# A change to a kernel

A Trainium2 kernel in raw Bass. Each change is traced through the code before it is run; then its result is given, and at the end why.

## The inputs

From the reference program:

~~~python
D_MODEL = 1024
BATCH = 1
SEQ = 512
DEPTH = 1
CHUNK = 64
N_META = 16
EPS = 1e-6
POOL_WIDTH = 512
POOL_GROUPS = 4
POOL_GROUP_DIM = POOL_WIDTH // POOL_GROUPS
POOL_WINDOWS = (2, 4, 8, 16)
GLA_HEADS = 4
GLA_DK = 64
GLA_DV = 128
GLA_KEY = GLA_HEADS * GLA_DK
GLA_VAL = GLA_HEADS * GLA_DV
GLA_GATE_RANK = 16
GLA_TAU = 16.0
D_FF = 4 * D_MODEL
IN_SIZES = (POOL_WIDTH, GLA_KEY, GLA_KEY, GLA_VAL, GLA_VAL, GLA_GATE_RANK, D_MODEL, D_MODEL)
N_IN = sum(IN_SIZES)
IN_SPLITS = [int(s) for s in np.cumsum(IN_SIZES)[:-1]]
MEM_LEN = 256
D_MIX = D_MODEL
D_RWKV = D_MIX // 2
D_CONV = D_MIX - D_RWKV
RWKV_HEAD = 64
RWKV_HEADS = D_RWKV // RWKV_HEAD
CONV_WIDTH = 31
DECAY_LORA = 64
AAA_LORA = 64
MV_LORA = 32
GATE_LORA = 128
XA_HEADS = 4
XA_HEAD_DIM = D_MODEL // XA_HEADS
D_FF_2 = -(-8 * D_MODEL // (3 * 256)) * 256
RMS_EPS = 1e-6
LN_EPS = 1e-5
GN_EPS = 64e-5
DECAY_SCALE = math.exp(-0.5)
N_RWKV_COLS = 3 * D_RWKV + DECAY_LORA + AAA_LORA + GATE_LORA
def setup_inputs(seed=0):
    out = dict(first_inputs(seed))
    for name, value in second_inputs(seed + 1).items():
        if name != "x":
            out[name + "_2"] = value
    return out
def setup_inputs(seed=0):
    import zlib
    import numpy as np
    out = dict(_drawn_inputs(seed))
    spreads = {}
    factors = {'b_gate': 3.307, 'gla_norm': 2.672, 'conv_ln_b_2': 4.667, 'k_k_2': 5.777, 'lnx_b_2': 5.768}
    for name, (base, spread) in spreads.items():
        noise = np.random.default_rng([zlib.crc32(name.encode()), seed]).standard_normal(out[name].shape)
        drawn = base * np.exp(spread * noise) if base else spread * noise
        out[name] = __import__('jax').numpy.asarray(drawn.astype(out[name].dtype))
    for name, factor in factors.items():
        out[name] = (out[name] * factor).astype(out[name].dtype)
    return out
~~~

## The kernel

This version passes the check below. Parts that the changes do not touch are left out, as marked.

~~~python
import concourse.bass as bass
from concourse import mybir
from contextlib import ExitStack
import math
P = 128
UNIT = 2048
DECAY = math.exp(-0.5)
CSH = 26
LAST = {1: 30, 2: 30, 3: 30 - CSH}
PFIRST = 3
TURNS_2 = """
aaaallaaasasxaxxXaXaaxXxXsxxxXnnnnXsXXlnsyyyyYnnYnyYnnnnnnYYnnnnsnnyyyYlYnlYnnnnnnsnnlnnsnnnnwtnltttwt
# ... lines 13 to 17 left out
c.ggccp.ch.hphcgpg.cghcp.cg.p.gc.hpgmggcpcph.cpphgpc.gpchp.ppimhmipmchciicfgimipimpfcmcccmcggmipfifp
# ... lines 19 to 48 left out
def unit_list():
# ... lines 50 to 52 left out
    def pair(tag, w, c0, n, nk=8, r0=0):
        for i in range(n):
            t(tag, w, r0, nk, (c0 + 256 * i, c0 + 256 * i + 128))
# ... lines 56 to 98 left out
    def up(self, sem, key, by=1):
        self.total[sem] = self.total.get(sem, 0) + by
        self.value[key] = (sem, self.total[sem])
        return self.handle(sem), by
# ... lines 103 to 108 left out
class Dry:
# ... lines 110 to 112 left out
    tensor_tensor_scan = tensor_reduce = copy_predicated = tensor_copy = memset = reciprocal = op
    dma_start = then_inc = wait_ge = op
class Eng:
    def __init__(self, raw, letter, book, value):
        self.raw, self.letter, self.book, self.value, self.seen = raw, letter, book, value, {}
    def wait_ge(self, *keys):
        for key in keys:
# ... lines 120 to 122 left out
            if n > self.seen.get(sem, 0):
                self.seen[sem] = n
                self.raw.wait_ge(self.book.handle(sem), n)
    def up(self, *key):
        stage = key[1] if key[0] == "mm" else key[0]
        return self.book.up(self.letter + "_" + stage.split(".")[0], key)
    def landed(self, sem, *key):
        return self.book.up("d_" + sem, key, 16)
    def mm(self, out_, l, x, start=True, stop=True):
        return self.raw.matmul(out_, l, x, start=start, stop=stop)
    def tr(self, out_, in_, idn):
        return self.raw.transpose(out_, in_, idn)
    def act(self, out_, in_, fn, scale=1.0, bias=0.0):
        return self.raw.activation(out_, in_, fn, bias=bias, scale=scale)
    def cp(self, out_, in_, scale=1.0):
        return self.raw.activation(out_, in_, mybir.ActivationFunctionType.Copy, scale=scale)
    def tt(self, out_, a, b, o):
        return self.raw.tensor_tensor(out_, a, b, o)
    def ts(self, out_, a, s1, o1, s2=None, o2=None):
        if o2 is None:
            return self.raw.tensor_scalar(out_, a, s1, None, o1)
        return self.raw.tensor_scalar(out_, a, s1, s2, o1, o2)
    def stt(self, out_, a, s, b, o1, o2):
        return self.raw.scalar_tensor_tensor(out=out_, in0=a, scalar=s, in1=b, op0=o1, op1=o2)
    def dma(self, dst, src):
        return self.raw.dma_start(dst, src)
class Plan:
    def __init__(self):
        self.steps, self.bank, self.before = [], {}, {}
# ... lines 152 to 273 left out
def schedule():
# ... lines 275 to 281 left out
    def bg_gla():
# ... lines 283 to 297 left out
        for lv in range(7):
# ... lines 299 to 309 left out
            for tp in range(2):
                for par in range(2):
                    pl.take("M", "gla.sc", lv, 2 * tp + par)
                put("gla.score", lv, tp)
                for par in range(2):
                    pl.rel("M", "gla.sc", lv, 2 * tp + par)
# ... lines 316 to 387 left out
        K = ("t.a" if h else "t.a_m", 2 + j)
# ... lines 389 to 571 left out
    def bg_prep():
        for hp in range(4):
# ... lines 574 to 587 left out
            put("prep.kk", hp)
# ... lines 589 to 973 left out
def program(nc, wstream, vecs, cf, cu, xT, metaT, memT, pmix, gup, wau, gupg, out, x2s, kvs):
# ... lines 975 to 979 left out
    with ctx:
        def sb(name, shape, dt=f32):
            return ctx.enter_context(nc.sbuf_tensor(name, shape, dt))
        raw = [sb(f"raw{i}", [P, UNIT]) for i in range(2)]
# ... lines 984 to 1036 left out
        def mask4(name):
            return mask(name).unsqueeze(1).to_broadcast([P, 4, 128])
# ... lines 1039 to 1046 left out
        def v4(x):
            return x.rearrange("p (a b) -> p a b", b=128)
        def c64(x):
            return x.rearrange("p (a b) -> p a b", b=64)
        def ps(*key):
            return banks[pl.bank[key]]
# ... lines 1053 to 1096 left out
        SC = [F(62 + z) for z in range(4)]
# ... lines 1098 to 1112 left out
        def mem_hl(k):
            ks = slice((k % 2) * 256, (k % 2) * 256 + 256)
            return R(4 + k // 2)[:, ks], R(k // 2)[:, ks]
        def mem2_hl(k):
            ks = slice((k % 2) * 256, (k % 2) * 256 + 256)
# ... lines 1118 to 1144 left out
        CHUNKS = [(a, slice(64 * par, 64 * par + 64), slice(128 * a + 64 * par, 128 * a + 64 * par + 64),
                   slice(64 * a, 64 * a + 64)) for a in range(4) for par in range(2)]
        sg, at, TC, TD, kkv, kp, Pp, nB = F(38), F(39), F(65), F(66), F(67), F(69), F(0), F(1)
        Y1, M2, ND, SS = F(8), F(9), F(19), F(20)
        STAT = {
# ... lines 1150 to 1245 left out
        def tensor(e):
            def dense(n, j, b, k, x, N, done=None, c0=0):
                _, _, _, nk, _, w, _ = UNITS[n]
                b = b[0:w, c0:c0 + N]
# ... lines 1250 to 1258 left out
            def mm(n, j, i, half):
                tag, nk = UNITS[n][0], UNITS[n][3]
                K = ("t." + tag, i)
                if half == 0:
                    e.wait_ge(freed(*K))
                for k in range(nk // 2) if half == 0 else range(nk // 2, nk):
                    dense(n, j, ps(*K), k, operand(tag, i, k), 256 if tag == "km" else 512, K)
# ... lines 1266 to 1291 left out
                xh, xl = xw(k)
                parts_ = ((WH, xh, [("w.hi", n, c), ("in.xh", k), ("in.msh",)]), (WH, xl, [("in.x", k), ("in.ms",)]),
                          (WL, xh, [("w.lo", n, c)]))
                for i, (w, x, keys) in enumerate(parts_):
                    e.wait_ge(*keys)
                    for j in range(2):
                        for h in range(2):
                            K = ("t." + UNITS[n][0] + ("" if h else "_m"), i0 + j)
                            if k == 0 and i == 0:
                                e.wait_ge(freed(*K))
                            a = (2 * k + j) * 128
                            t = e.mm(ps(*K)[:, 0:264], w[n % 2][:, a:a + 128], x[:, 264 * h:264 * h + 264],
                                     start=(k == 0 and i == 0), stop=(k == 7 and i == 2))
                            if k == 7 and i == 2:
                                t.then_inc(*e.up("mm", *K))
            def kt(n, j, i, k):
                K = ("t." + UNITS[n][0], i)
                if k == 0:
                    e.wait_ge(freed(*K))
                dense(n, j, ps(*K), k, operand(UNITS[n][0], i, k), 512, K)
            def ko(n, i0, k):
                tag = UNITS[n][0]
                for j in range(2):
                    K = ("t." + tag, i0 + j)
                    if k == 0:
                        e.wait_ge(freed(*K))
                    dense(n, j, ps(*K), k, operand(tag, i0 + j, k), 256 if tag == "km" else 512, K)
            def rows(n, i, name, k0=0, k1=8):
                K = ("t." + UNITS[n][0], n, i)
                b = ps(*K)
                w = 16 if name == "m" else 128
                t0 = 0 if name == "m" else 128 * i
                if k0 == 0:
                    e.wait_ge(freed(*K))
                for k in range(k0, k1):
                    rh, rl = WH[n % 2][:, k * 256:k * 256 + 256], WL[n % 2][:, k * 256:k * 256 + 256]
                    if name == "m":
                        xh, xl = [x[:, 0:16] for x in xw(k)]
                        key = ("in.ms",)
                    else:
                        xh, xl, key = operand(UNITS[n][0], i, k)
                        xh, xl = xh[:, t0:t0 + w], xl[:, t0:t0 + w]
                    e.wait_ge(("w.lo", n, k // 4), key)
                    e.mm(b[0:w, 0:256], xh, rh, start=(k == 0), stop=False)
                    e.mm(b[0:w, 0:256], xh, rl, start=False, stop=False)
                    t = e.mm(b[0:w, 0:256], xl, rh, start=False, stop=(k == 7))
                if k1 == 8:
                    t.then_inc(*e.up("mm", *K))
            def cols(s):
                acc, tmps, _, rows_, m, _, _, _ = STAT[s]
                b = ps(s + ".c")
                e.wait_ge(freed(s + ".c"), acc_end(s), ("in.cf",))
                for i in range(nt_of(s)):
                    c = slice(i * 128, i * 128 + rows_)
                    t = e.mm(b[0:rows_, i:i + 1], acc[:, c], mat(m)[:, 0:1], stop=s not in LATE)
                    if s in LATE:
                        e.wait_ge((s + ".sq", 7))
                        t = e.mm(b[0:rows_, i:i + 1], tmps[7 % len(tmps)][:, c], mat(m)[:, 0:1], start=False)
                t.then_inc(*e.up("mm", s + ".c"))
            def spread(s):
                n = STAT[s][3]
                b, o = ps(s + ".s"), tn_of(s)
                e.wait_ge(freed(s + ".s"), (s + ".rt",))
                for i in range(nt_of(s)):
                    t = e.mm(b[:, i * 128:i * 128 + n], o[:, i:i + 1].to_broadcast([n, 128]), ident[0:n, 0:n])
                t.then_inc(*e.up("mm", s + ".s"))
            def idle(m):
                e.wait_ge(freed("idle"))
                for i in range(m):
                    e.mm(ps("idle")[:, 0:256], WH[0][:, 0:128], half(R(32), 0))
            def gla_gate(i, h):
                n0, n1, _, _ = gate_parts(i, h)
                e.wait_ge(freed("gla.g", i, h), ("t.lr", 0), ("t.lr_m", 0), ("in.gu",))
                e.mm(ps("gla.g", i, h)[:, 0:n1 - n0], gup_sb[:, i * 128:(i + 1) * 128],
                     lrs[:, n0:n1]).then_inc(*e.up("mm", "gla.g", i, h))
            def gla_score(lv, tp):
                kk = [F(57 + i) if lv < 6 else k_ap(i)[:, 16:528] for i in range(2)]
                qq = [F(51 + i) if lv < 6 else F(27 + i) for i in range(2)]
                for par in range(2):
                    e.wait_ge(freed("gla.sc", lv, 2 * tp + par))
# ... lines 1372 to 1384 stand in the diff
                for tt in range(4):
                    t = e.tr(b[:, tt * 128:(tt + 1) * 128], F(57 + i)[:, tt * 128:(tt + 1) * 128], ident)
                t.then_inc(*e.up("mm", "gla.kt", i))
            def gla_turnm(i):
                e.wait_ge(freed("gla.kmt", i), ("gla.km", i))
                e.tr(ps("gla.kmt", i)[0:16, 0:128], sm[:, 32 + 16 * i:48 + 16 * i],
                     ident).then_inc(*e.up("mm", "gla.kmt", i))
            def gla_state0():
                b = ps("gla.s", 0)
                vn = pl.base["v"]
                e.wait_ge(freed("gla.s", 0), ("gla.kmt", 1), ("t.v", vn[1], 4))
                for i in range(2):
                    for hh in range(2):
                        h = 2 * i + hh
                        t = e.mm(b[hh * 64:hh * 64 + 64, i * 128:(i + 1) * 128], khm[:, h * 64:h * 64 + 64],
                                 vmeta[:, h * 128:(h + 1) * 128])
                t.then_inc(*e.up("mm", "gla.s", 0))
            def gla_state(c):
                b, s0 = ps("gla.s", c + 1), 64 * (c % 2)
                e.wait_ge(freed("gla.s", c + 1))
                for i in range(2):
                    for hh in range(2):
                        h = 2 * i + hh
                        t = e.mm(b[hh * 64:hh * 64 + 64, i * 128:(i + 1) * 128],
                                 F(59 + i)[s0:s0 + 64, (c // 2) * 128 + hh * 64:(c // 2) * 128 + hh * 64 + 64],
                                 F(29 + c // 2)[s0:s0 + 64, h * 128:(h + 1) * 128])
                t.then_inc(*e.up("mm", "gla.s", c + 1))
            def gla_out(i):
                for hh in range(2):
                    e.wait_ge(freed("gla.o", 2 * i + hh))
                e.wait_ge(("gla.sc", 6, 3), ("gla.s", 7), ("gla.s", 0), ("gla.qh", 1))
                for tt in range(4):
                    cs = slice(tt * 128, (tt + 1) * 128)
                    for hh in range(2):
                        h = 2 * i + hh
                        e.mm(ps("gla.o", h)[:, cs], F(29 + tt)[:, h * 128:(h + 1) * 128],
                             SC[2 * (tt // 2) + hh][:, (2 * (tt % 2) + i) * 128:(2 * (tt % 2) + i + 1) * 128], stop=False)
                    for c in (2 * tt, 2 * tt + 1):
                        cs = slice(c * 64, (c + 1) * 64)
                        for hh in range(2):
                            rows_ = slice(hh * 64, hh * 64 + 64)
                            t = e.mm(ps("gla.o", 2 * i + hh)[:, cs], S(c, i)[rows_, :], F(51 + i)[rows_, cs], start=False,
                                     stop=(c % 2 == 1))
                            if c == 7:
                                t.then_inc(*e.up("mm", "gla.o", 2 * i + hh))
            def mix(g):
                e.wait_ge(freed("in.mx", g), ("in.pool", g), ("in.pm",))
                e.mm(ps("in.mx", g)[:, :], pmx[:, g * 128:(g + 1) * 128], F(43 + g)).then_inc(*e.up("mm", "in.mx", g))
            def conv_mean():
                b = ps("conv.mean")
                e.wait_ge(freed("conv.mean"), ("conv.g", 0, 30), ("conv.acc", 1), ("conv.acc", 2), ("conv.j",))
                for i in range(4):
                    t = e.mm(b[:, :], mat("ones512"), CO[i], start=(i == 0), stop=(i == 3))
                t.then_inc(*e.up("mm", "conv.mean"))
            def prep_gates(hp):
                hs = slice(hp * 128, (hp + 1) * 128)
                e.wait_ge(freed("prep.w", hp), p_key(12), ("prep.wau",))
                e.mm(ps("prep.w", hp)[:, :], wau_sb[0:64, hs], F(36)[0:64, :]).then_inc(*e.up("mm", "prep.w", hp))
                e.wait_ge(freed("prep.a", hp))
                e.mm(ps("prep.a", hp)[:, :], wau_sb[64:128, hs], F(36)[64:128, :]).then_inc(*e.up("mm", "prep.a", hp))
            def halves(b, src, two):
                for tt in range(4):
                    t = e.mm(b[:, 2 * tt:2 * tt + 2], src[:, tt * 128:(tt + 1) * 128], two)
                return t
            def per_head(b, cols_):
                for tt in range(4):
                    for hh in range(2):
                        t = e.mm(b[64 * hh:64 * hh + 64, tt * 128:(tt + 1) * 128],
                                 cols_[:, 2 * tt + hh:2 * tt + hh + 1].to_broadcast([P, 64]), ident)
                return t
            def turn(b, src):
                for tt in range(4):
                    cs = slice(tt * 128, (tt + 1) * 128)
                    t = e.tr(b[:, cs], src[:, cs], ident)
                return t
            def prep_norm(hp):
                e.wait_ge(freed("prep.n", hp), ("prep.q2", hp))
                halves(ps("prep.n", hp), TC, blk2).then_inc(*e.up("mm", "prep.n", hp))
            def prep_kn(hp):
                e.wait_ge(freed("prep.kn", hp), ("prep.pw", hp))
                per_head(ps("prep.kn", hp), tn[:, 36:44]).then_inc(*e.up("mm", "prep.kn", hp))
# ... lines 1466 to 1469 left out
                turn(ps("prep.vt", hp), F(VS[hp])).then_inc(*e.up("mm", "prep.vt", hp))
            def prep_turn(hp, c):
                e.wait_ge(freed("prep.t", hp, c), ("prep." + ("nB", "K", "P")[c], hp))
                turn(ps("prep.t", hp, c), (nB, F(KS[hp]), Pp)[c]).then_inc(*e.up("mm", "prep.t", hp, c))
            HALVES = (slice(0, 64), slice(64, 128))
# ... lines 1475 to 1477 left out
            def prod(what, lhs, rhs, hp):
# ... lines 1479 to 1481 left out
                for _, rows_, cs, bl in CHUNKS:
                    t = [e.mm(ps(K, hp, hh)[rows_, bl], lhs[hs, cs], rhs[hs, cs]) for hh, hs in enumerate(HALVES)]
                    if bl.stop == 256 and rows_.stop == 128:
# ... lines 1485 to 1495 left out
            def head_tz(hp, lv):
# ... lines 1497 to 1499 left out
                for a, rows_, _, bl in CHUNKS:
                    h = rows_.start // 64
                    t = [e.mm(ps(K, hp, hh, lv)[HALVES[h ^ hh], bl], head_bufs(hp, hh)[2][rows_, bl],
                              ident[rows_, rows_]) for hh in range(2)]
                    if (a, h) == (3, 1):
                        done2(t, K, hp, lv)
            def head_x(hp, lv):
# ... lines 1507 to 1509 left out
                for a, rows_, _, bl in CHUNKS:
                    h = rows_.start // 64
                    t = [e.mm(parts(ps(K, hp, hh, lv)[HALVES[h ^ hh], 32 * a:32 * a + 32], lv),
                              head_bufs(hp, hh)[1][rows_, bl],
                              later(head_bufs(hp, hh)[2][rows_, bl], lv)) for hh in range(2)]
                    if (a, h) == (3, 1):
                        done2(t, K, hp, lv)
            def head_z(hp, lv):
# ... lines 1518 to 1520 left out
                for a, rows_, _, bl in CHUNKS:
                    h = rows_.start // 64
                    t = [e.mm(ps(K, hp, hh, lv)[rows_, 32 * a:32 * a + 32], head_bufs(hp, hh)[3][HALVES[h ^ hh], bl],
# ... lines 1524 to 1526 left out
            def head_px(hp, hh):
# ... lines 1528 to 1530 left out
                for a, rows_, _, bl in CHUNKS:
                    t = e.mm(b[rows_, bl], PK[rows_, bl], Vt[rows_, a * 128 + s0:a * 128 + s0 + 64])
                t.then_inc(*e.up("mm", "head.px", hp, hh))
            def head_gh(hp, hh):
                s0 = 64 * hh
                _, _, Z, _, PX, _, _, _ = head_bufs(hp, hh)
                b, Pt = ps("head.gh", hp, hh), prep_bufs(hp)[3]
                e.wait_ge(freed("head.gh", hp, hh), ("head.z", hp, hh, 5), ("head.px", hp, hh))
                for a, rows_, _, bl in CHUNKS:
                    t = e.mm(b[rows_, a * 128:a * 128 + 64], Z[rows_, bl], Pt[rows_, a * 128 + s0:a * 128 + s0 + 64])
                for a, rows_, _, bl in CHUNKS:
                    t = e.mm(b[rows_, a * 128 + 64:a * 128 + 128], Z[rows_, bl], PX[rows_, bl])
                t.then_inc(*e.up("mm", "head.gh", hp, hh))
            def fin_y1(hp):
# ... lines 1545 to 1548 left out
                for a, rows_, _, bl in CHUNKS:
                    for hh in range(2):
                        _, _, _, _, _, _, QT, GH = head_bufs(hp, hh)
                        t = e.mm(ps("fin.y1", hp, rows_.start // 64)[64 * hh:64 * hh + 64, bl],
                                 GH[rows_, a * 128:a * 128 + 64], QT[rows_, bl])
# ... lines 1554 to 1565 left out
            def fin_n(hp):
# ... lines 1567 to 1569 left out
                for a in range(4):
                    now = [(par, hh) for a_, par, hh in STATE if a_ == a]
                    for par, hh in now:
                        kc = slice(a * 128 + 64 * hh, a * 128 + 64 * hh + 64)
                        e.mm(ps("fin.n", hp, par)[HALVES[hh], a * 64:(a + 1) * 64], Kt[HALVES[par], kc],
                             Vt[HALVES[par], kc], stop=False)
                    for par, hh in now:
                        kc = slice(a * 128 + 64 * hh, a * 128 + 64 * hh + 64)
# ... lines 1578 to 1589 left out
            def fin_yc(hp):
# ... lines 1591 to 1595 left out
                two = [(slice(64 * hh, 64 * hh + 64), *head_bufs(hp, hh)[5:8]) for hh in range(2)]
                for a, rows_, _, bl in CHUNKS:
                    o = ps("fin.yc", hp, rows_.start // 64)
                    for hs, RT, _, _ in two:
                        e.mm(o[hs, bl], Vt[rows_, a * 128 + hs.start:a * 128 + hs.stop], RT[rows_, bl], stop=False)
                    for hs, _, QT, GH in two:
                        t = e.mm(o[hs, bl], GH[rows_, a * 128 + 64:a * 128 + 128], QT[rows_, bl], start=False)
                t.then_inc(*e.up("mm", "fin.yc", hp))
            def fin_y(hp):
                b = ps("fin.y", hp)
                e.wait_ge(freed("fin.y", hp), ("fin.s", hp, 6), ("fin.y1", hp))
                for _, _, cs, _ in CHUNKS:
                    for hh in range(2):
                        hs = slice(64 * hh, 64 * hh + 64)
                        t = e.mm(b[hs, cs], SS[hs, cs], Y1[hs, cs])
# ... lines 1611 to 1616 left out
                halves(ps("fin.var", hp), ND, blk2).then_inc(*e.up("mm", "fin.var", hp))
            def fin_rs(hp):
                e.wait_ge(freed("fin.rs", hp), ("fin.pw", hp))
                per_head(ps("fin.rs", hp), tn[:, 44:52]).then_inc(*e.up("mm", "fin.rs", hp))
# ... lines 1621 to 1655 left out
        def scalar(e):
# ... lines 1657 to 1662 left out
            def piece(n, c):
                a, b = cut_list(n)[c]
                e.wait_ge(("w.in", n, c))
                e.cp(WH[n % 2][:, a:b], raw[n % 2][:, a:b]).then_inc(*e.up("w.hi", n, c))
            def split(n):
                for c, (a, b) in enumerate(cut_list(n)):
                    e.wait_ge(("w.in", n), used(n - 2))
                    e.cp(WH[n % 2][:, a:b], raw[n % 2][:, a:b]).then_inc(*e.up("w.hi", n, c))
# ... lines 1671 to 1908 left out
            def att_score(h, tt):
                c = 16 * (h % 2) + 4 * tt
                e.wait_ge(("att.mx", h, tt), ("mm", "t.wb", 7))
                e.raw.activation(pr_ap(h, tt), ps("att.s", h, tt)[:, 0:256], ACT.Exp, bias=sm[:, c:c + 1], scale=1.0,
# ... lines 1913 to 1950 left out
            run(e, {
# ... lines 1952 to 1957 left out
                "prep.decay": prep_decay, "prep.kk": prep_kk, "prep.v": prep_v, "prep.scale": prep_scale, "prep.shift": prep_shift,
# ... lines 1959 to 1964 left out
        def vector(e):
# ... lines 1966 to 1971 left out
            def split(n):
                for c, (a, b) in enumerate(cut_list(n)):
                    lo(("w.lo", n, c), WL[n % 2][:, a:b], raw[n % 2][:, a:b], WH[n % 2][:, a:b], "w.hi", n, c)
# ... lines 1975 to 1977 left out
            def piece(n, c):
                a, b = cut_list(n)[c]
                lo(("w.lo", n, c), WL[n % 2][:, a:b], raw[n % 2][:, a:b], WH[n % 2][:, a:b], "w.hi", n, c)
# ... lines 1981 to 1986 left out
                lo(("in.ms",), x_meta(1), mg, x_meta(0), "in.msh")
            def sq_in(k):
                if k:
                    acc, tmps = STAT["in.rs"][0], STAT["in.rs"][1]
                    e.wait_ge(("in.rs.sq", k), ("in.rs.acc", k - 1) if k > 1 else ("in.rs.sq", 0))
                    e.tt(acc, acc, tmps[k % len(tmps)], ADD).then_inc(*e.up("in.rs.acc", k))
            def sum_im():
                e.wait_ge(("in.msq",))
                e.raw.tensor_reduce(msq[:, :], mg2.rearrange("p k t -> p t k"), mybir.AxisListType.X,
                                    ADD).then_inc(*e.up("in.mq"))
            def cols(s):
                e.wait_ge(("mm", s + ".c"))
                e.ts(tn_of(s), ps(s + ".c")[0:STAT[s][3], 0:nt_of(s)], STAT[s][6], ADD).then_inc(*e.up(s + ".c"))
            def normed(tag, i, dst, rows_=P):
                b0, b1 = ps("t." + tag + "_m", i), ps("t." + tag, i)
                e.wait_ge(("mm", "t." + tag + "_m", i), ("in.rm.s",))
                e.tt(dst[:, 0:16], b0[0:rows_, 0:16], mrs[0:rows_, :], MUL)
                e.wait_ge(("in.rs.s",))
                e.tt(dst[:, 16:264], b0[0:rows_, 16:264], RSTD[0:rows_, 0:248], MUL).then_inc(*e.up("t." + tag + "_m", i))
                e.wait_ge(("mm", "t." + tag, i))
                e.tt(dst[:, 264:528], b1[0:rows_, 0:264], RSTD[0:rows_, 248:512], MUL).then_inc(*e.up("t." + tag, i))
            def ev_a(i):
                normed("a", i, a_ap(i))
            def ev_k(i):
                normed("k", i, k_ap(i))
            def ev_lr(i):
                normed("lr", i, lrs, 16)
            def ev_q(i):
                e.wait_ge(("mm", "t.q", i))
                e.stt(F(27 + i), ps("t.q", i)[:, :], 0.125, RSTD, MUL, MUL).then_inc(*e.up("t.q", i))
            def ev_v(n, i):
                uu = n - pl.base["v"][0]
                e.wait_ge(("mm", "t.v", n, i), ("in.rm.rt",) if i == 4 else ("in.rs.rt",))
                dst, m, s = (vmeta, 16, rcm) if i == 4 else (F(29 + i), P, rc4[:, i:i + 1])
                e.ts(dst[:, 256 * uu:256 * uu + 256], ps("t.v", n, i)[0:m, 0:256], s, MUL).then_inc(*e.up("t.v", n, i))
            def cu_():
                e.wait_ge(("in.cu",))
                e.raw.tensor_copy(U[:, :], cu_raw).then_inc(*e.up("in.U"))
            def pool(g):
                src = cur = a_ap(g)
                width = 1
                for s in range(g + 1):
                    n0 = 2 * width - 1
                    dst = F(47, 528) if s % 2 == 0 else F(47, 1056)[:, 528:1056]
                    if s == 0:
                        e.wait_ge(("t.a", g), ("t.a_m", g), ("in.pool", g - 1) if g else None)
                    else:
                        e.wait_ge(("in.pl", g, s - 1))
                    e.tt(dst[:, n0:528], cur[:, n0:528], cur[:, n0 - width:528 - width], ADD).then_inc(*e.up("in.pl", g, s))
                    cur, width = dst, 2 * width
                e.wait_ge(("in.pl", g, g))
                e.stt(F(43 + g), cur[:, 16:528], 1.0 / width, src[:, 16:528], MUL, SUB).then_inc(*e.up("in.pool", g))
            def gla_gate(i, h):
                n0, n1, _, yy = gate_parts(i, h)
                e.wait_ge(("gla.ab", i, h))
                e.ts(yy, ps("gla.g", i, h)[:, 0:n1 - n0], vec("b_gate", i), ADD, s2=0.0,
                     o2=MIN).then_inc(*e.up("gla.g", i, h))
            def gla_scan(i):
                for h in range(2):
                    n0, n1, xx, yy = gate_parts(i, h)
                    e.wait_ge(("gla.ln", i, h), ("gla.g", i, h))
                    e.tt(b_ap(i)[:, n0:n1], yy, xx, SUB).then_inc(*e.up("gla.bb", i, h))
                e.wait_ge(("gla.bb", i, 1), ("in.U",))
                e.raw.tensor_tensor_scan(bs(i), RS528, b_ap(i), 0.0, MUL, ADD).then_inc(*e.up("gla.b", i))
            def gla_zero():
                e.wait_ge(("gla.b", 1))
                for z in range(4):
                    e.raw.memset(SC[z], 0.0).then_inc(*e.up("gla.sc", -1, z))
            def gla_exp(lv, i):
                m = 32 >> lv
                v3 = bs(i, 16, 528).rearrange("p (a b) -> p a b", b=2 * m)
                ref = v3[:, :, m - 1:m].to_broadcast([P, 256 // m, 2 * m])
                d3 = Dm[i].rearrange("p (a b) -> p a b", b=2 * m)
                e.wait_ge(("gla.b", i))
                if lv:
                    e.wait_ge(("gla.fk", lv - 1, i), ("gla.fq", lv - 1, i))
                e.tt(d3, v3, ref, SUB).then_inc(*e.up("gla.d", lv, i))
            def gla_prod(lv, i):
                e.wait_ge(("gla.e", lv, i), ("t.q", i), ("mm", "gla.sc", lv - 1, 3) if lv else None)
                e.tt(F(51 + i), Dm[i], F(27 + i), MUL).then_inc(*e.up("gla.fq", lv, i))
            def gla_score(lv, tp):
                for z in (2 * tp, 2 * tp + 1):
                    e.wait_ge(("mm", "gla.sc", lv, z), ("gla.sc", lv - 1, z))
                    e.raw.copy_predicated(v4(SC[z]), mask4(f"g{lv}"),
                                          v4(ps("gla.sc", lv, z)[:, :])).then_inc(*e.up("gla.sc", lv, z))
            def gla_ends(i):
                v3 = bs(i, 16, 528).rearrange("p (a b) -> p a b", b=64)
                d3 = Dm[i].rearrange("p (a b) -> p a b", b=64)
                sk = sm[:, 32 + 16 * i:48 + 16 * i]
                e.wait_ge(("gla.eb", i), ("mm", "gla.sc", 6, 3))
                e.tt(F(51 + i), Dm[i], F(27 + i), MUL).then_inc(*e.up("gla.qh", i))
                e.wait_ge(("gla.qh", i))
                e.tt(d3, v3, v3[:, :, 63:64].to_broadcast([P, 8, 64]), SUB).then_inc(*e.up("gla.dk", i))
                e.tt(sk, bs(i, 0, 16), bs(i, 15, 16).to_broadcast([P, 16]), SUB).then_inc(*e.up("gla.dm", i))
                e.wait_ge(("gla.ek", i))
                e.tt(F(57 + i), Dm[i], k_ap(i)[:, 16:528], MUL).then_inc(*e.up("gla.kh", i))
                e.wait_ge(("gla.em", i))
                e.tt(sk, sk, k_ap(i)[:, 0:16], MUL).then_inc(*e.up("gla.km", i))
            def gla_state(c):
                b = ps("gla.s", c + 1)
                e.wait_ge(("mm", "gla.s", c + 1), ("gla.s", c), ("gla.sa", c) if c else None, ("gla.se", 1))
                for i in range(2):
                    e.stt(S(c + 1, i), S(c, i), sm[:, 8 * i + c:8 * i + c + 1], b[:, i * 128:(i + 1) * 128],
                          MUL, ADD).then_inc(*e.up("gla.s" if i else "gla.sa", c + 1))
            def gla_norm(h):
                e.wait_ge((f"gla.n{h}.s",))
                e.stt(F(OS[h]), F(OS[h]), vec("gla_norm", h), F(60), MUL, MUL).then_inc(*e.up("gla.y", h))
            def mix(g):
                lo_scaled(("in.mx", g), R(39 + g), ps("in.mx", g)[:, :], vec("pool_scale", g), R(34 + g), "in.mxh", g)
            def ev_r(i):
                e.wait_ge(("mm", "t.r", i), ("mm", "t.po", 7))
                e.tt(F(34 + i), ps("t.r", i)[:, :], RSTD, MUL).then_inc(*e.up("t.r", i))
            def ev_ga(i):
                e.wait_ge(("mm", "t.ga", i), ("in.ya", i - 2) if i >= 2 else None)
                e.tt((TMP, TMP2)[i % 2], ps("t.ga", i)[:, :], RSTD, MUL).then_inc(*e.up("t.ga", i))
            def ev_gb(i):
                e.wait_ge(("mm", "t.gb", i), ("in.x", 7))
                e.tt(F(i), ps("t.gb", i)[:, :], RSTD, MUL).then_inc(*e.up("t.gb", i))
            def og(h):
                e.wait_ge(("gla.y", h), ("in.r", h))
                e.tt(F(OS[h]), F(OS[h]), F(34 + h), MUL).then_inc(*e.up("in.og", h))
                lo(("in.os", h), R(29 + h), F(OS[h]), R(62 + h), "in.oh", h)
            def ev_go(i):
                e.wait_ge(("mm", "t.go", i), ("in.gb", i))
                e.tt(F(i), ps("t.go", i)[:, :], F(i), MUL).then_inc(*e.up("t.go", i))
            def go_lo(i):
                lo(("in.m", i), R(16 + i), F(i), R(8 + i), "in.mh2", i)
            def ev_wo(i):
                e.wait_ge(("mm", "t.wo", i), ("in.xd2", i))
                e.tt(F(i), F(i), ps("t.wo", i)[:, :], ADD).then_inc(*e.up("t.wo", i))
                lo_scaled(("ffn.u", i), R(32 + i), F(i), vec("norm_ffn", i), R(24 + i), "ffn.uh", i)
            def gfg_():
                c = vcol("norm_final")
                g = vcol("norm_gains_2")
                e.tt(gfg, V[:, c:c + 8], V[:, g:g + 8], MUL).then_inc(*e.up("ffn.gfg"))
            def ev_f1(i):
                e.wait_ge(("mm", "t.f1", i), ("ffn.rs.s",), ("ffn.h", i - 2) if i >= 2 else None)
                e.stt(F(56 + i % 2), ps("t.f1", i)[:, :], 0.0, RSTD, MAX, MUL).then_inc(*e.up("t.f1", i))
            def ev_f2(i):
                q = i % 8
                if i < 8:
                    e.wait_ge(("ffn.rs.sq", q), ("ffn.u", q))
                else:
                    e.wait_ge(("t.f2", i - 8))
                e.wait_ge(("mm", "t.f2", i))
                e.tt(F(q), F(q), ps("t.f2", i)[:, :], ADD).then_inc(*e.up("t.f2", i))
                if i >= 24:
                    lo_scaled(("mid.x", q), R(16 + q), F(q), gfg[:, q:q + 1], R(8 + q), "mid.xh", q)
            def midb():
                cA, cB = tn_of("mid.a"), tn_of("mid.b")
                e.wait_ge(("mid.a.rt",), ("mid.b.c",))
                e.tt(cB, cB, cA, MUL).then_inc(*e.up("mid.b0"))
                e.wait_ge(("mid.b0",))
                e.tt(cB, cB, cA, MUL).then_inc(*e.up("mid.b1"))
                e.wait_ge(("mid.b1",))
                e.ts(cB, cB, 1e-6, ADD).then_inc(*e.up("mid.b2"))
                e.wait_ge(("mid.b3",))
                e.tt(cB, cB, cA, MUL).then_inc(*e.up("mid.b.rt"))
            def cvz():
                e.wait_ge(("mm", "t.f2", 31))
                for i in range(4):
                    e.raw.memset(ZC[i][:, 0:30], 0.0).then_inc(*e.up("mid.z", i))
            def ev_cv(idx):
                i, j = idx // 2, idx % 2
                e.wait_ge(("mm", "t.cv", idx), ("mid.b.s",))
                if j == 0:
                    e.stt(ZC[i][:, 30:542], ps("t.cv", idx)[:, :], 0.5, RSTD, MUL, MUL).then_inc(*e.up("t.cv", idx))
                    return
# ... lines 2155 to 2208 left out
            def prep_scan(hp):
                e.wait_ge(("prep.sg", hp), ("in.U",), ("prep.P", hp - 1) if hp else ("mm", "mid.b.c"))
                e.raw.tensor_tensor_scan(TC, RS512, sg, 0.0, MUL, ADD).then_inc(*e.up("prep.tb", hp))
# ... lines 2212 to 2253 left out
            def head_a(hp, hh):
                K = ("head.a", hp, hh)
                e.wait_ge(("mm", *K), ("head.zi", hp, hh))
                e.raw.copy_predicated(c64(head_bufs(hp, hh)[2]), half4("u0"), c64(ps(*K)[:, 0:256])).then_inc(*e.up(*K))
# ... lines 2258 to 2290 left out
            def fin_s0(hp):
                e.wait_ge(("mm", "fin.y", hp - 1) if hp else None)
                e.raw.memset(SS[:, 0:64], 0.0).then_inc(*e.up("fin.s00", hp))
                e.wait_ge(("fin.n", hp, 0))
                e.raw.tensor_copy(SS[:, 64:128], ND[:, 0:64]).then_inc(*e.up("fin.s", hp, 0))
# ... lines 2296 to 2360 left out
            def att_score(h, tt):
# ... lines 2362 to 2364 left out
                e.raw.tensor_reduce(nm, ps("att.s", h, tt)[:, 0:256], mybir.AxisListType.X, MAX,
                                    negate=True).then_inc(*e.up("att.mx", h, tt))
                e.wait_ge(("att.s", h, tt))
                e.raw.reciprocal(ss, ss).then_inc(*e.up("att.rc", h, tt))
# ... lines 2369 to 2412 left out
        def gpsimd(e):
# ... lines 2414 to 2424 left out
            def gla_prod(lv, i):
                e.wait_ge(("gla.e", lv, i), ("t.k", i),
                          ("mm", "gla.sc", lv - 1, 3) if lv else ("gla.b", 1))
# ... lines 2428 to 2510 left out
        def sync(e):
            def load(n):
# ... lines 2513 to 2516 left out
                e.dma(raw[n % 2][:, 0:sz],
                      wstream[o:o + P * sz].rearrange("(p n) -> p n", n=sz)).then_inc(*e.landed(f"w{n % 2}", "w.in", n))
            def pro():
# ... lines 2520 to 2522 left out
                def piece(c):
                    a, b = cut_list(0)[c]
                    e.dma(raw[0][:, a:b], w0[:, a:b]).then_inc(*e.landed(f"w0{c}", "w.in", 0, c))
# ... lines 2526 to 2683 left out
~~~

## The check

Each version is built for the chip and then run in the instruction-level simulator with its race detector on. The run must end, and the outputs must be finite and agree with the reference within bounds. A version can fail by a data race, a semaphore race, a deadlock, NaN or inf, wrong values, a read of memory that it has not written, or a refusal by the build. The simulator fills memory that was never written with NaN and refuses most reads of bytes that still belong to an earlier tile.

## Change 1, to the kernel above

~~~diff
--- before.py
+++ after.py
@@ -1372,13 +1372,16 @@
                 if lv < 6:
                     e.wait_ge(("gla.fk", lv, 1), ("gla.fq", lv, 1))
                 for tl in range(2):
-                    cs = slice((2 * tp + tl) * 128, (2 * tp + tl + 1) * 128)
                     for i in range(2):
-                        for par in range(2):
-                            K, rows_ = ("gla.sc", lv, 2 * tp + par), slice(64 * par, 64 * par + 64)
-                            t = e.mm(ps(*K)[:, (2 * tl + i) * 128:(2 * tl + i + 1) * 128], kk[i][rows_, cs], qq[i][rows_, cs])
-                            if (tl, i) == (1, 1):
-                                t.then_inc(*e.up("mm", *K))
+                        for ch in range(2):
+                            c0 = (2 * tp + tl) * 128 + 64 * ch
+                            o0 = (2 * tl + i) * 128 + 64 * ch
+                            for par in range(2):
+                                K, rows_ = ("gla.sc", lv, 2 * tp + par), slice(64 * par, 64 * par + 64)
+                                t = e.mm(ps(*K)[64 * ch:64 * ch + 64, o0:o0 + 64], kk[i][rows_, c0:c0 + 64],
+                                         qq[i][rows_, c0:c0 + 64])
+                                if (tl, i, ch) == (1, 1, 1):
+                                    t.then_inc(*e.up("mm", *K))
             def gla_turn(i):
                 b = ps("gla.kt", i)
                 e.wait_ge(freed("gla.kt", i), ("gla.kh", i))
~~~

### Trace

1. The diff has one hunk, in the tensor engine's `gla_score(lv, tp)`.
   - `cs`, a 128-column slice, is removed.
   - A loop `ch in range(2)` is added, with `c0 = (2 * tp + tl) * 128 + 64 * ch` and `o0 = (2 * tl + i) * 128 + 64 * ch`.
   - The matmul output changes from `ps(*K)[:, 128 columns]` to `ps(*K)[64 * ch:64 * ch + 64, o0:o0 + 64]`. Both operands shrink to 64 columns.
   - The increment condition becomes `(tl, i, ch) == (1, 1, 1)`. The keys `("mm", "gla.sc", lv, 2*tp+par)`, the banks and the preceding waits stay the same.

2. Indices.
   - First trip, tp=0, tl=0, i=0, ch=0: c0=0, o0=0, output partitions 0:64, columns 0:64.
   - With ch=1: c0=64, o0=64, partitions 64:128, columns 64:128.
   - Middle trip, tp=0, tl=1, i=0, ch=1: c0=192, o0=320, so columns 320:384.
   - Last trip, tp=1, tl=1, i=1, ch=1: c0=448, o0=448, both ending at 512.
   - For lv=6 the stationary side is `k_ap(i)[:, 16:528]`, 512 wide, so 448:512 is inside it. Nothing runs out of bounds.

3. Legality of each matmul. Contraction is over partitions 64*par to 64*par+64, and the output starts at PSUM partition 64*ch. The 64 stationary columns give 64 output partitions. The Trainium skill's TensorE page allows tile positions that follow operand start partitions at 0/32/64/96. Row start 0 or 64 and column start 0 or 64 satisfy that. `gla_state` has the same form: `b[hh * 64:hh * 64 + 64, ...]` from `F(59 + i)[s0:s0 + 64, ...]`. The output is fp32, 64 columns inside one bank. The operands are legal.

4. Could two row tiles now meet in one bank? `par` picks the row tile, and it also picks the key `2 * tp + par`. The schedule takes both keys, `pl.take("M", "gla.sc", lv, 2 * tp + par)` for par 0 and 1, before releasing either, so the two banks are live together and distinct. Bank par=0 receives only row tile 0, and bank par=1 only row tile 64. The two `ch` values are different column tiles on disjoint partitions of one bank, which the PSUM page permits at the same time. The suspicion closes on `K` depending on `par`.

5. Accumulation flags. Every call uses the default `start=True, stop=True`. Each output block receives one matmul, with contraction over 64 partitions, and no later matmul adds to it. The PSUM page says a first-matmul flag clears bits over bank × quadrants, never data. The block for tl=0 therefore keeps its values when tl=1 clears the bits. No partial sum is lost.

6. Increments. For a given par there are 2×2×2 = 8 matmuls, and only (1,1,1) increments. That is one increment per key, par 0 then par 1, the same count and order as before. Could the last increment arrive before an earlier ch=0 matmul has landed? The TensorE page states that MATMULs start and end in program order, including across tile positions, so the final one covers all eight. `gla_score` on VectorE waits on `("mm", "gla.sc", lv, z)` and is ordered after all eight. Waits on `("mm", "gla.sc", lv - 1, 3)`, which guard reuse of `F(51+i)`, `F(57+i)`, also keep their meaning, since par=1 of tp=1 is still the final matmul of the level.

7. Which scores are no longer computed? In each 128×128 block the quadrants (partitions 0:64, columns 64:128) and (64:128, 0:64) are dropped. These pair a key in one 64-token chunk with a query in the neighbouring chunk. VectorE's consumer is `copy_predicated(v4(SC[z]), mask4(f"g{lv}"), v4(ps("gla.sc", lv, z)[:, :]))`. Does any mask select a dropped quadrant? The mask construction is left out.
   - `gla_exp` sets `m = 32 >> lv` and references position m-1 within groups of `2 * m`: 64 tokens at lv=0, 32 at lv=1, 2 at lv=5. These levels pair positions inside one 64-token group.
   - Level 6 uses raw q and k, which carries no decay factor and so fits the diagonal only.
   - Cross-chunk influence is added through `S(c, i)` in `gla_out`, for each 64-column chunk c, and `gla_state(c)` builds those states from 64-row chunks. A mask taking the cross-chunk scores in (partitions 0:64, columns 64:128) would count those pairs twice.

   Every useful score therefore lies in a block still computed.

8. What does `gla_out` read in the dropped quadrants? It multiplies complete 128-column slices of `SC`. `gla_zero` runs `memset(SC[z], 0.0)`, and the copy replaces only predicated elements, so those quadrants stay 0 as before. The values close here.

9. The remaining access is the VectorE copy, which still addresses `ps(...)[:, :]`, all 128 partitions and 512 columns. Half of that is now unwritten by this step, for example partitions 0:64, columns 448:512. Who wrote those bytes last?
   - Banks come from the shared pool "M", and the allocator is left out. Some earlier tenants fill 512 columns (`spread` with 4×128 columns), while others fill only 264. Coverage of both banks before lv=0 cannot be established from the printed lines.
   - If the bytes are stale, they come from earlier PE writes that precede this step on the same queue, behind `freed(...)`. The VectorE wait then orders them as well, so no race arises.
   - If they were never written they hold NaN. A predicated copy leaves the destination unchanged where the mask is false, so the NaN is not stored in `SC` and cannot reach `gla_out`. A failure would need the simulator to object to the unselected source read itself.

   This is a residual risk, not an established fault.

10. Bank sharing between VectorE's read and PE's next write is unchanged. The next tenant still waits on `freed` of its key, and the read footprint is the same full bank.

11. Weighing. Indices, tile positions, increments and bank separation close with certainty. The values close through the 64-token grouping and the zeroed `SC`. The riskiest access is the full-bank copy in step 9. It is closed for values by `copy_predicated` with a mask confined to 64-token groups, and stays open only for a possible complaint about unwritten PSUM bytes. The forecast is that the version passes, with a never-written read as the main alternative.

Verdict before the run: it passes the check (chance of passing: 72 in 100).

### Result

The version read memory that it had not written, or went out of bounds.

~~~text
RuntimeError: Attempt to read data for psum tensor ps5 (id: 6) accessed memory that's partially uninitialized
~~~

## Trying a fix

Step 9 located this read: VectorE's `gla_score` copies all of `ps("gla.sc", lv, z)[:, :]`, half of it unwritten by the change. `ps5` is likely one of those banks; "partially uninitialized" fits. The predicate does not exempt unselected source bytes, so the copy must address only written blocks.

~~~diff
--- before.py
+++ after.py
@@ -2071,6 +2071,10 @@
                 for z in (2 * tp, 2 * tp + 1):
                     e.wait_ge(("mm", "gla.sc", lv, z), ("gla.sc", lv - 1, z))
-                    e.raw.copy_predicated(v4(SC[z]), mask4(f"g{lv}"),
-                                          v4(ps("gla.sc", lv, z)[:, :])).then_inc(*e.up("gla.sc", lv, z))
+                    for ch in range(2):
+                        r = slice(64 * ch, 64 * ch + 64)
+                        t = e.raw.copy_predicated(v4(SC[z])[r, :, r],
+                                                  mask(f"g{lv}")[r, r].unsqueeze(1).to_broadcast([64, 4, 64]),
+                                                  v4(ps("gla.sc", lv, z)[:, :])[r, :, r])
+                    t.then_inc(*e.up("gla.sc", lv, z))
             def gla_ends(i):
                 v3 = bs(i, 16, 528).rearrange("p (a b) -> p a b", b=64)
~~~

Each copy now reads four 64-by-64 blocks that the eight matmuls of its key wrote; the dropped blocks of `SC` keep the zeros of `gla_zero`. The key still gets one increment, on the second copy, as `normed` does for its first pair of writes. The remaining risks are the slicing of the left-out `mask` and a mask that selects a cross-chunk score; the 64-token grouping speaks against the latter. Chance of passing: 85 in 100.

The patched version passed the check.

The run confirms that confining the copy to the written blocks removes the failing read, and the values still agree. Since the patch changes this copy alone, the run also bears out that `ps5` is a score bank, which the try marks only as likely. The patched version was not run on a chip. The patch cures the read and keeps the smaller matmuls. It gives up the single copy per key for two. No other printed place needs mending.

## Why change 1 failed

A predicate limits which destination elements are stored; it does not shrink the source that the check counts as read. The rule comes from the message together with the run: only this copy was changed, and the version passed. Before the change, the four 128-column matmuls of each key filled the whole bank, whatever the earlier tenants had written there.

On a chip, the PSUM page says unwritten bytes keep their old data. With a mask confined to 64-token groups, as `gla_exp` and the repair's own slices indicate, those bytes would not be stored, so likely only the checker objects; not run.

The trace in hindsight. Step 9 reached the exact place, then weighed it wrongly. Its sentence "A predicated copy leaves the destination unchanged where the mask is false, so the NaN is not stored" is true of the values. It named an objection to the read itself only as a residual risk, although the check fails "a read of memory that it has not written" as such. Set against the 128 × 512 = 65536 elements that the copy names, the matmuls of one key supply 8 × 64 × 64 = 32768. Step 9 itself noted this missing half.

Step 9 also left safety resting on earlier tenants having filled the bank, an accident of the schedule, and step 11 weighed that as residual.

Steps 6 and 8 hold. Step 7 deduces that cross-chunk scores are unused; the patched version's diagonal-only copies pass with the right values, which agrees with it.

To carry over. When a change shrinks what an instruction writes, compare the written region with the full access pattern of every reader: a predicated copy in this check reads its whole source, whatever the mask selects.
